# A change to a kernel

A Trainium2 kernel in Tile. Each change is traced through the code before it is run; then its result is given, and at the end why.

## The inputs

From the reference program:

~~~python
D_MODEL = 1024
BATCH = 1
SEQ = 256
DEPTH = 2
N_BRANCH = 4
BRANCH_WIDTH = 256
SGU_HEADS = 4
SGU_HEAD_DIM = BRANCH_WIDTH // SGU_HEADS
SGU_CHUNK = 128
CONV_WIDTH = 3
POOL_WINDOWS = (2, 4, 8, 16)
POOL_GROUPS = len(POOL_WINDOWS)
POOL_GROUP_DIM = BRANCH_WIDTH // POOL_GROUPS
GLA_HEADS = 4
GLA_DK = 32
GLA_DV = BRANCH_WIDTH // GLA_HEADS
GLA_RANK = 16
GLA_TAU = 16.0
GLA_CHUNK = 64
D_FF = 2816
N_EXPERTS = 8
TOP_K = 2
EPS = 1e-6
A_COLS = 2 * BRANCH_WIDTH
B_COLS = 3 * BRANCH_WIDTH
C_COLS = BRANCH_WIDTH
D_COLS = 2 * GLA_HEADS * GLA_DK + 2 * GLA_HEADS * GLA_DV + GLA_RANK
G_COLS = N_BRANCH * D_MODEL
IN_COLS = A_COLS + B_COLS + C_COLS + D_COLS + G_COLS
SPLITS = (A_COLS, A_COLS + B_COLS, A_COLS + B_COLS + C_COLS, A_COLS + B_COLS + C_COLS + D_COLS)
N_DENSE = (DEPTH + 1) // 2
N_MOE = DEPTH // 2
kernel_name = "hybrid_gated_multimixer_moe_trunk"
~~~

The reference program's inputs, by name, type and shape:

~~~text
x: float32 [1, 256, 1024]
norm_mix: float32 [2, 1024]
w_in: float32 [2, 1024, 6416]
b_gate: float32 [2, 4, 1024]
sgu_w: float32 [2, 4, 128, 128]
sgu_b: float32 [2, 4, 128]
sgu_norm: float32 [2, 256]
conv_w: float32 [2, 3, 256]
conv_b: float32 [2, 256]
pool_w: float32 [2, 4, 64, 64]
pool_scale: float32 [2, 256]
gla_wg2: float32 [2, 16, 128]
gla_bg: float32 [2, 128]
gla_norm: float32 [2, 64]
branch_proj: float32 [2, 4, 256, 1024]
w_out: float32 [2, 1024, 1024]
norm_ffn: float32 [2, 1024]
ffn_w1: float32 [1, 1024, 2816]
ffn_w3: float32 [1, 1024, 2816]
ffn_w2: float32 [1, 2816, 1024]
moe_router: float32 [1, 1024, 8]
moe_w1: float32 [1, 8, 1024, 2816]
moe_w3: float32 [1, 8, 1024, 2816]
moe_w2: float32 [1, 8, 2816, 1024]
final_norm: float32 [1024]
~~~

## The kernel

This version passes the check below. Parts that the changes do not touch are left out, as marked.

~~~python
from contextlib import ExitStack
import concourse.bass as bass
import concourse.tile as tile
from concourse import mybir
from concourse.masks import make_identity
from concourse._compat import with_exitstack
F32 = mybir.dt.float32
F32R = mybir.dt.float32r
BF16 = mybir.dt.bfloat16
I32 = mybir.dt.int32
AF = mybir.ActivationFunctionType
ALU = mybir.AluOpType
AX = mybir.AxisListType
P = 128
D = 1024
T = 256
NT = T // P
NK = D // P
L = 2
DFF = 2816
NE = 8
EPS = 1e-6
DK = 32
TAU_INV = 1.0 / 16.0
WINDOWS = (2, 4, 8, 16)
SGU_H = 4
COL_U, COL_V = 0, 256
COL_XIN, COL_GB, COL_GC = 512, 768, 1024
COL_Z = 1280
COL_QK, COL_GV, COL_GR, COL_GLR = 1536, 1792, 2048, 2304
COL_GATE = 2320
BRANCH_ORDER = (1, 2, 0, 3)
SLOTS = {
    "dense": {"raw": "ABCD", "hi": "EFGH", "lo": "IJKL"},
    "moe": {"raw": "ABCDHL", "hi": "EFG", "lo": "IJK"},
}
HOLD = 3
NTOK = 2
FT = DFF // P
CHUNKS = [(c, min(512, DFF - c)) for c in range(0, DFF, 512)]
PARAM_ROWS = (("b_gate", 32), ("conv_w", 6), ("conv_b", 2), ("pool_scale", 2), ("gla_bg", 1), ("sgu_b", 4))
NROW = L * sum(n for _, n in PARAM_ROWS)
class WeightStream:
    def __init__(self, nc, pool, plan, slots):
        self.nc, self.pool, self.plan = nc, pool, plan
        self.owner = {}
        self.where = []
        turn = {"raw": -1, "hi": -1, "lo": -1}
        for *_, phase in plan:
            now = {}
            for kind, names in slots[phase].items():
                turn[kind] = (turn[kind] + 1) % len(names)
                now[kind] = names[turn[kind]]
            self.where.append(now)
        self.raw, self.hi, self.lo = {}, {}, {}
        self.nload = self.nhi = self.nlo = self.nuse = self.done = 0
    def take(self, kind, j, dt):
        slot = self.where[j][kind]
        if slot in self.owner:
            k, n = self.owner[slot]
            if n >= (self.nlo if k == "raw" else self.done):
                return None
        self.owner[slot] = (kind, j)
        return self.pool.tile([P, 2048], dt, tag=slot, name=slot)
    def load(self, ahead=99):
        while self.nload < min(len(self.plan), self.nuse + ahead):
            _, ap, k, c, _ = self.plan[self.nload]
            t = self.take("raw", self.nload, F32)
            if t is None:
                return
            self.nc.sync.dma_start(t[:, : k * c].rearrange("p (k c) -> p k c", k=k), ap)
            self.raw[self.nload] = t
            self.nload += 1
    def split_hi(self):
        j = self.nhi
        if j >= self.nload:
            return False
        t = self.take("hi", j, F32R)
        if t is None:
            return False
        _, _, k, c, _ = self.plan[j]
        n = k * c
        self.nc.scalar.activation(t[:, :n], self.raw[j][:, :n], AF.Copy)
        self.hi[j] = t
        self.nhi += 1
        return True
    def split_lo(self, parts=1):
        j = self.nlo
        if j >= self.nhi:
            return False
        t = self.take("lo", j, F32R)
        if t is None:
            return False
        _, _, k, c, _ = self.plan[j]
        n = k * c // parts
        for i in range(parts):
            s = slice(i * n, (i + 1) * n)
            self.nc.vector.tensor_tensor(t[:, s], self.raw[j][:, s], self.hi[j][:, s].bitcast(F32), op=ALU.subtract)
        self.lo[j] = t
        del self.raw[j]
        self.nlo += 1
        self.load()
        return True
    def split(self, upto=10**9, parts=1):
        while self.nlo < min(upto, len(self.plan)):
            if not ((self.nhi > self.nlo or self.split_hi()) and self.split_lo(parts)):
                return
    def get_many(self, keys, ahead=True):
        self.done = self.nuse
        self.load()
        out = []
        for key in keys:
            i = self.nuse
            assert self.plan[i][0] == key, (self.plan[i][0], key)
            self.split(i + 1)
            assert self.nlo > i, key
            _, _, k, c, _ = self.plan[i]
            out.append(tuple(t.pop(i)[:, : k * c].rearrange("p (k c) -> p k c", k=k) for t in (self.hi, self.lo)))
            self.nuse += 1
        if ahead:
            self.split()
        return out
    def get(self, key):
        return self.get_many([key])[0]
class Trunk:
    def __init__(self, ctx, tc, a, layers=tuple(range(L)), parts=("mix", "ffn"), final=True):
        self.ctx, self.tc, self.nc, self.a = ctx, tc, tc.nc, a
        self.layers, self.parts, self.final = layers, parts, final
        nc = self.nc
        self.const = ctx.enter_context(tc.tile_pool(name="const", bufs=1))
        self.gainp = ctx.enter_context(tc.tile_pool(name="gain", bufs=1))
        self.wpool = ctx.enter_context(tc.tile_pool(name="wts", bufs=1))
        self.psum = ctx.enter_context(tc.tile_pool(name="psum", bufs=4, space=bass.MemoryType.PSUM))
        self.hpool = ExitStack()
        self.hT = self.hpool.enter_context(self.pool("hT", side="right"))
        self.ident = self.const.tile([P, P], F32, name="ident")
        make_identity(nc, self.ident)
        self.mhalf = self.const.tile([P, 8], F32, name="mhalf")
        nc.gpsimd.memset(self.mhalf, -0.5)
        self.ws = WeightStream(nc, self.wpool, self.plan(), SLOTS)
        x = a["x"].rearrange("b (t p) d -> p (b t) d", p=P)
        self.x = []
        for t in range(NT):
            xt = self.const.tile([P, D], F32, name=f"x{t}")
            nc.sync.dma_start(xt, x[:, t, :])
            self.x.append(xt)
            if t == 0:
                self.load_gain(a["norm_mix" if "mix" in parts else "norm_ffn"][layers[0]], nc.sync)
        self.ws.load()
        self.begin_norm()
        for t in range(NT):
            self.norm(t)
        self.ws.split()
    def pool(self, name, bufs=1, side=None):
        return self.tc.tile_pool(name=name, bufs=bufs, side=side, reuse_waits="tile")
    def mm(self, name="mm"):
        return self.psum.tile([P, 512], F32, tag="mm", name=name)
    def acc(self, name="acc"):
        return self.psum.tile([P, 512], F32, tag="acc", name=name)
    def plan(self):
        a, out = self.a, []
        def cols(w, c0, n):
            return w[:, c0 : c0 + n].rearrange("(k p) c -> p k c", p=P)
        def rows(w, k0, nk, c0, n):
            return w[k0 * P : (k0 + nk) * P, c0 : c0 + n].rearrange("(k p) c -> p k c", p=P)
        def add(key, ap, k, c, phase="dense"):
            out.append((key, ap, k, c, phase))
        for l in self.layers:
            if "mix" in self.parts:
                w = a["w_in"][l]
                for c0 in (COL_GV, COL_U, COL_V, COL_QK, COL_GR, COL_XIN, COL_GC, COL_GB, COL_Z):
                    add(("in", l, c0), cols(w, c0, 256), 8, 256)
                for i in BRANCH_ORDER:
                    add(("proj", l, i), rows(a["branch_proj"][l, i], 0, 2, 0, D), 2, D)
                    for j in range(4):
                        add(("gate", l, i, j), cols(w, COL_GATE + i * D + j * 256, 256), 8, 256)
                for k in range(4):
                    add(("out", l, k), rows(a["w_out"][l], 2 * k, 2, 0, D), 2, D)
            if "ffn" not in self.parts:
                continue
            i = l // 2
            if l % 2 == 0:
                def w2(j):
                    add(("w2", l, j), rows(a["ffn_w2"][i], 2 * j, 2, 0, D), 2, D)
                nj = FT // 2
                for j in range(nj):
                    add(("w1", l, j), cols(a["ffn_w1"][i], j * 256, 256), 8, 256)
                    add(("w3", l, j), cols(a["ffn_w3"][i], j * 256, 256), 8, 256)
                    if 1 <= j < nj - 2:
                        w2(j - 1)
                for j in range(nj - 3, nj):
                    w2(j)
            else:
                steps = [(e, c) for e in range(NE) for c in range(len(CHUNKS))]
                for s in range(len(steps) + 1):
                    if s < len(steps):
                        e, c = steps[s]
                        c0, n = CHUNKS[c]
                        nk = 2048 // n
                        for nm in ("w1", "w3"):
                            for k in range(NK // nk):
                                add((nm, l, e, c, k), rows(a["moe_" + nm][i, e], k * nk, nk, c0, n), nk, n, "moe")
                    if s >= 1:
                        e, c = steps[s - 1]
                        c0, n = CHUNKS[c]
                        for k in range(n // 256):
                            add(("w2", l, e, c, k), rows(a["moe_w2"][i, e], c0 // P + 2 * k, 2, 0, D), 2, D, "moe")
        return out
    def bcast(self, t, src, n, eng=None):
        (eng or self.nc.gpsimd).dma_start(t, bass.AP(tensor=src.tensor, offset=src.offset, ap=[[0, P], [1, n]]))
    def load_gain(self, src, eng=None):
        self.gain = self.gainp.tile([P, D], F32, tag="gain", name="gain")
        self.bcast(self.gain, src, D, eng)
    def setup_mix(self):
        nc, a, c = self.nc, self.a, self.mconst
        stage = c.tile([NROW, P], F32, name="stage")
        r = 0
        self.row = {}
        for name, n in PARAM_ROWS:
            src = a[name].rearrange({2: "l (c p) -> (l c) p", 3: "l i (c p) -> (l i c) p"}[len(a[name].shape)], p=P)
            nc.sync.dma_start(stage[r : r + L * n, :], src)
            self.row[name] = (r, n)
            r += L * n
        self.glr_raw = c.tile([P, NK, 16], F32, name="glr_raw")
        self.wg2 = c.tile([16, P], F32, name="wg2")
        self.sguw = c.tile([P, SGU_H, P], F32, name="sguw")
        self.poolw = c.tile([P, 2, P], F32, name="poolw")
        nc.gpsimd.memset(self.poolw, 0.0)
        self.sgun = c.tile([P, 256], F32, name="sgun")
        self.glan = c.tile([P, 64], F32, name="glan")
        self.load_mix(self.layers[0], nc.sync)
        self.cols = c.tile([P, NROW], F32, name="cols")
        ps = self.acc("colps")
        nc.tensor.transpose(ps[:, :NROW], stage, self.ident[:NROW, :NROW])
        nc.vector.tensor_copy(self.cols, ps[:, :NROW])
        reset = c.tile([P, T], F32, name="reset")
# ... lines 237 to 239 left out
        ones = c.tile([P, T], F32, name="ones")
        nc.vector.memset(ones, 1.0)
        self.ones = ones
        hmask = c.tile([P, T], F32, name="hmask")
# ... lines 244 to 247 left out
        cm = c.tile([P, P], F32, name="cmf")
# ... lines 249 to 251 left out
        cmask = c.tile([P, P], I32, name="cmask")
        nc.vector.tensor_copy(cmask, cm)
        self.cmask = cmask
        self.invc = c.tile([P, 2, T], F32, name="invc")
        with self.pool("count") as cp:
            pos_i = cp.tile([P, T], I32, name="pos_i")
            nc.gpsimd.iota(pos_i, pattern=[[1, T]], base=1, channel_multiplier=0)
            pos = cp.tile([P, T], F32, name="pos")
            nc.vector.tensor_copy(pos, pos_i)
            for g, w in enumerate(WINDOWS):
                q = (g % 2) * 64
                nc.vector.tensor_scalar(self.invc[q : q + 64, g // 2, :], pos[q : q + 64, :], float(w), None, op0=ALU.min)
        nc.vector.reciprocal(self.invc, self.invc)
        self.kim = c.tile([P, 4, T], F32, name="kim")
        nc.gpsimd.memset(self.kim, 0.0)
        self.sc = [c.tile([P, 4, P], F32, name=f"sc{t}") for t in range(NT)]
        self.kez = [c.tile([P, 2, P], F32, name=f"kez{t}") for t in range(NT)]
# ... lines 269 to 271 left out
        self.qd = c.tile([P, 8, 64], F32, name="qd")
        nc.gpsimd.memset(self.qd, 0.0)
        self.csum = c.tile([P, 2, 16 + T], F32, name="csum")
        nc.gpsimd.memset(self.csum, 0.0)
        self.ypad = c.tile([P, 2, 2 + T], F32, name="ypad")
        nc.gpsimd.memset(self.ypad, 0.0)
    def load_mix(self, l, eng):
        a = self.a
        eng.dma_start(self.glr_raw, a["w_in"][l, :, COL_GLR : COL_GLR + 16].rearrange("(k p) c -> p k c", p=P))
        eng.dma_start(self.wg2, a["gla_wg2"][l])
        eng.dma_start(self.sguw, a["sgu_w"][l].rearrange("h t s -> t h s"))
        self.bcast(self.sgun, a["sgu_norm"][l], 256, eng)
        self.bcast(self.glan, a["gla_norm"][l], 64, eng)
        for g in range(4):
            q = (g % 2) * 64
            eng.dma_start(self.poolw[q : q + 64, g // 2, q : q + 64], a["pool_w"][l, g])
    def col(self, l, name, i=0):
        r, n = self.row[name]
        return self.cols[:, r + l * n + i : r + l * n + i + 1]
    def hilo(self, hi, lo, src, scale=None):
        nc = self.nc
        if scale is None:
            nc.scalar.activation(hi, src, AF.Copy)
            nc.vector.tensor_tensor(lo, src, hi.bitcast(F32), op=ALU.subtract)
        else:
            nc.scalar.activation(hi, src, AF.Copy, scale=scale)
            nc.vector.scalar_tensor_tensor(lo, src, scale, hi.bitcast(F32), op0=ALU.mult, op1=ALU.subtract)
    def rstd(self, pool, ms, n, scale):
        nc = self.nc
        t = pool.tile([P, n], F32, tag="rstd", name="rstd")
        nc.vector.tensor_scalar(t, ms, scale, EPS, op0=ALU.mult, op1=ALU.add)
        r = pool.tile([P, n], F32, tag="rstd2", name="rstd2")
        nc.gpsimd.tensor_tensor(r, t, self.mhalf[:, :n], op=ALU.pow)
        return r
    def square(self, t, c, out, ms):
        s = slice(c * 512, (c + 1) * 512)
        self.nc.scalar.activation(out[:, s], self.x[t][:, s], AF.Square, accum_out=ms[:, c : c + 1])
    def mean_to_rstd(self, pool, ms):
        nc = self.nc
        m = pool.tile([P, 1], F32, tag="msum", name="msum", bufs=2)
        nc.vector.tensor_scalar(m, ms[:, 0:1], ms[:, 1:2], None, op0=ALU.add)
        return self.rstd(pool, m, 1, 1.0 / D)
    def scale_tile(self, t, c, r, out):
        s = slice(c * 512, (c + 1) * 512)
        self.nc.vector.scalar_tensor_tensor(out[:, s], self.x[t][:, s], r, self.gain[:, s], op0=ALU.mult, op1=ALU.mult)
    def new_ms(self, pool):
        return pool.tile([P, 2], F32, tag="ms", name="ms", bufs=2)
    def begin_norm(self):
        self.npool = ExitStack()
        self.np = self.npool.enter_context(self.pool("norm", side="right"))
        self.h = tuple(self.hT.tile([P, NK, T], F32R, tag=f"hT{n}", name=f"hT{n}") for n in ("hi", "lo"))
        self.htok = [self.np.tile([P, D], F32, name=f"h{t}") for t in range(NT)]
    def norm(self, t, ms=None):
        nc = self.nc
        h = self.htok[t]
        if ms is None:
            ms = self.new_ms(self.np)
            for c in range(2):
                self.square(t, c, h, ms)
        r = self.mean_to_rstd(self.np, ms)
        banks = []
        for c in range(2):
            self.scale_tile(t, c, r, h)
            ps = self.mm("hps")
            for k in range(4):
                nc.tensor.transpose(ps[:, k * P : (k + 1) * P], h[:, (4 * c + k) * P : (4 * c + k + 1) * P], self.ident)
            banks.append(ps)
        part = [(slice(None), slice(4 * c, 4 * c + 4), slice(t * P, (t + 1) * P)) for c in range(2)]
        for c in range(2):
            nc.scalar.activation(self.h[0][part[c]], banks[c].rearrange("p (k c) -> p k c", k=4), AF.Copy)
        for c in range(2):
            nc.vector.tensor_tensor(
                self.h[1][part[c]], banks[c].rearrange("p (k c) -> p k c", k=4), self.h[0][part[c]].bitcast(F32), op=ALU.subtract
            )
    def transition(self, banks, group):
        ws = self.ws
        self.begin_norm()
        with self.tc.manual_schedule():
            ms = [self.new_ms(self.np) for _ in range(NT)]
            def finish(t, c):
                group(t, c)
                self.add_x(banks, t, c)
                self.square(t, c, self.htok[t], ms[t])
            finish(0, 0)
            finish(0, 1)
            ws.split_hi()
            group(1, 0)
            self.norm(0, ms[0])
            self.add_x(banks, 1, 0)
            self.square(1, 0, self.htok[1], ms[1])
            ws.split_lo()
            finish(1, 1)
        self.norm(1, ms[1])
    def end_norm(self, next_src):
        self.npool.close()
        self.load_gain(next_src)
    def prod(self, ps, lhs, rhs, ks, start=True, stop=True):
        nc = self.nc
        steps = [(i, j, k) for i, j in ((0, 0), (1, 0), (0, 1)) for k in ks]
        for n, (i, j, k) in enumerate(steps):
            nc.tensor.matmul(ps, lhs(i, k), rhs(j, k), start=start and n == 0, stop=stop and n == len(steps) - 1)
    def feat(self, h, w, nk=NK, ps=None):
        if ps is None:
            ps = self.mm()
        for c in range(2):
            self.prod(ps[:, c * T : (c + 1) * T], lambda i, k: w[i][:, k, c * P : (c + 1) * P], lambda j, k: h[j][:, k, :], range(nk))
        return ps
    def tok(self, h, w):
        ps = self.mm()
        for t in range(NT):
            self.prod(ps[:, t * T : (t + 1) * T], lambda i, k: h[i][:, k, t * P : (t + 1) * P], lambda j, k: w[j][:, k, :], range(NK))
        return ps
    def head_norm(self, pool, dst, src, g):
        nc = self.nc
        sq = pool.tile([P, 512], F32, tag="hn_sq", name="hn_sq")
        nc.vector.tensor_tensor(sq, src, src, op=ALU.mult)
        ms = pool.tile([P, 8], F32, tag="hn_ms", name="hn_ms")
        nc.vector.tensor_reduce(ms, sq.rearrange("p (h d) -> p h d", d=64), op=ALU.add, axis=AX.X)
        r = self.rstd(pool, ms, 8, 1.0 / 64)
        nc.vector.tensor_tensor(
            dst.rearrange("p (h d) -> p h d", d=64),
            src.rearrange("p (h d) -> p h d", d=64),
            r[:, :, None].to_broadcast([P, 8, 64]),
            op=ALU.mult,
        )
        if g is not None:
            nc.vector.tensor_tensor(
                dst.rearrange("p (t c) -> p t c", t=NT),
                dst.rearrange("p (t c) -> p t c", t=NT),
                g[:, None, :].to_broadcast([P, NT, T]),
                op=ALU.mult,
            )
    def to_features(self, pool, name, src):
        return self.pair(pool, name, self.transposed(src, self.acc("trps")))
    def transposed(self, src, ps):
        psv = ps.rearrange("p (k t) -> p k t", k=2)
        for t in range(NT):
            for k in range(2):
                self.nc.tensor.transpose(
                    psv[:, k, t * P : (t + 1) * P], src[:, t * T + k * P : t * T + (k + 1) * P], self.ident
                )
        return psv
    def pair(self, pool, name, src, scale=None):
        hi = pool.tile([P, 2, T], F32R, name=name + "_hi")
        lo = pool.tile([P, 2, T], F32R, name=name + "_lo")
        if scale is None:
            self.hilo(hi, lo, src)
        else:
            for k in range(2):
                self.hilo(hi[:, k, :], lo[:, k, :], src[:, k, :], scale[k])
        return hi, lo
    def mixer(self, l, next_gain):
        nc = self.nc
        self.end_norm(next_gain)
        if l == self.layers[0]:
            self.setup_mix()
        with self.pool(f"mix{l}") as yp:
            y = self.branches(l, yp, self.h)
            if l + 1 in self.layers:
                self.load_mix(l + 1, nc.gpsimd)
            with self.pool(f"merged{l}") as op:
                self.merge(l, op, self.h, y)
    def branches(self, l, yp, h):
        nc, ws = self.nc, self.ws
        with self.pool(f"br{l}") as mp:
            gh = mp.tile([P, NK, 16], F32R, name="glr_hi")
            gl = mp.tile([P, NK, 16], F32R, name="glr_lo")
            self.hilo(gh, gl, self.glr_raw)
            v_tok = mp.tile([P, 512], F32, name="v_tok")
            nc.scalar.activation(v_tok, self.tok(h, ws.get(("in", l, COL_GV))), AF.Copy)
            u = mp.tile([P, 512], F32, name="u")
            nc.scalar.activation(u, self.tok(h, ws.get(("in", l, COL_U))), AF.Gelu_apprx_tanh)
            sv = mp.tile([P, 512], F32, name="sv")
            nc.scalar.activation(sv, self.tok(h, ws.get(("in", l, COL_V))), AF.Gelu_apprx_tanh)
            wq = ws.get(("in", l, COL_QK))
            psg = self.acc("psg")
            self.prod(psg[:16, :T], lambda i, k: (gh, gl)[i][:, k, :], lambda j, k: h[j][:, k, :], range(NK))
            glr = mp.tile([16, T], F32, name="glr")
            nc.scalar.activation(glr, psg[:16, :T], AF.Copy)
            psqk = self.feat(h, wq)
            psy = self.acc("psy")
            nc.tensor.matmul(psy[:, :T], self.wg2, glr, start=True, stop=True)
            gbg = self.col(l, "gla_bg")
            yv = mp.tile([P, T], F32, name="yv")
            nc.vector.tensor_scalar(yv, psy[:, :T], gbg, None, op0=ALU.add)
            ab = mp.tile([P, T], F32, name="ab")
            nc.scalar.activation(ab, yv, AF.Abs)
            nc.scalar.activation(ab, ab, AF.Exp, scale=-1.0)
            nc.scalar.activation(ab, ab, AF.Ln, bias=1.0)
            lg = mp.tile([P, T], F32, name="lg")
            nc.vector.scalar_tensor_tensor(lg, yv, 0.0, ab, op0=ALU.min, op1=ALU.subtract)
            cum = mp.tile([P, T], F32, name="cum")
            nc.vector.tensor_tensor_scan(cum, self.reset, lg, 0.0, op0=ALU.mult, op1=ALU.add)
            last = mp.tile([P, 4], F32, name="last")
            nc.vector.tensor_scalar(last, cum.rearrange("p (n c) -> p n c", c=64)[:, :, 63], TAU_INV, None, op0=ALU.mult)
            e1 = mp.tile([P, T], F32, tag="yv", name="e1")
            nc.scalar.activation(e1, cum, AF.Exp, scale=TAU_INV)
            e2 = mp.tile([P, T], F32, tag="ab", name="e2")
            nc.scalar.activation(e2, cum, AF.Exp, scale=-TAU_INV)
            dec = mp.tile([P, 4], F32, name="dec")
            nc.scalar.activation(dec, last, AF.Exp)
            ke = mp.tile([P, T], F32, name="ke")
            for n in range(4):
                s = slice(n * 64, (n + 1) * 64)
                nc.scalar.activation(ke[:, s], cum[:, s], AF.Exp, bias=last[:, n : n + 1], scale=-TAU_INV)
            nc.vector.scalar_tensor_tensor(
# ... lines 478 to 484 left out
            for hh in range(4):
                s = slice(hh * 32, (hh + 1) * 32)
                nc.vector.tensor_tensor(self.kim[s, hh, :], psqk[s, T:], e2[s, :], op=ALU.mult)
            nc.vector.tensor_tensor(ke, psqk[:, T:], ke, op=ALU.mult)
            rs = mp.tile([P, 512], F32, name="rs")
# ... lines 490 to 498 left out
            wt = mp.tile([P, SGU_H, P], F32, name="wt")
# ... lines 500 to 504 left out
            for hh in range(SGU_H):
                nc.tensor.transpose(ps[:, hh * P : (hh + 1) * P], self.sguw[:, hh, :], self.ident)
            nc.scalar.activation(wt, ps, AF.Copy)
            psm = self.acc("psm")
            for hh in range(SGU_H):
# ... lines 510 to 516 left out
            for hh in range(SGU_H):
                s = slice(hh * 64, (hh + 1) * 64)
                nc.vector.scalar_tensor_tensor(
                    u.rearrange("p (t c) -> p t c", t=NT)[:, :, s],
# ... lines 521 to 527 left out
            xin = mp.tile([P, 512], F32, name="xin")
            nc.scalar.activation(xin, self.feat(h, ws.get(("in", l, COL_XIN))), AF.Copy)
            psc = self.feat(h, ws.get(("in", l, COL_GC)))
            nc.vector.tensor_tensor(
                self.ypad[:, :, 2:], psc.rearrange("p (k t) -> p k t", k=2), xin.rearrange("p (k t) -> p k t", k=2), op=ALU.mult
            )
            cv = mp.tile([P, 2, T], F32, tag="xin", name="cv")
# ... lines 535 to 544 left out
            o = mp.tile([P, 512], F32, tag="sv", name="o")
# ... lines 546 to 560 left out
            for t in range(NT):
                po = pso[:, t * T : (t + 1) * T]
                first = True
                for j in range(2):
                    st = states[2 * t + j]
                    if st is None:
                        continue
                    nc.tensor.matmul(po, self.qd[:, 4 * t + j : 4 * t + j + 2, :], st, start=first, stop=False)
                    first = False
                for hh in range(4):
# ... lines 571 to 573 left out
                    )
            nc.scalar.activation(o, pso, AF.Copy)
            self.head_norm(mp, o, o, None)
            nc.vector.tensor_tensor(o, o, rs, op=ALU.mult)
            y[3] = self.to_features(yp, "yd", o)
            psz = self.feat(h, ws.get(("in", l, COL_Z)))
            z = mp.tile([P, 2, T], F32, name="z")
            nc.scalar.activation(z, psz.rearrange("p (k t) -> p k t", k=2), AF.Copy)
            pl = mp.tile([P, 2, T], F32, name="pl")
            for k in range(2):
                nc.vector.tensor_tensor_scan(self.csum[:, k, 16:], self.ones, z[:, k, :], 0.0, op0=ALU.mult, op1=ALU.add)
            for g, w in enumerate(WINDOWS):
                s = slice((g % 2) * 64, (g % 2) * 64 + 64)
                nc.vector.tensor_tensor(
                    pl[s, g // 2, :], self.csum[s, g // 2, 16:], self.csum[s, g // 2, 16 - w : 16 - w + T], op=ALU.subtract
                )
            nc.vector.tensor_tensor(pl, pl, self.invc, op=ALU.mult)
            nc.vector.tensor_tensor(pl, pl, z, op=ALU.subtract)
            psp = self.acc("psp")
            for k in range(2):
# ... lines 594 to 598 left out
    def merge(self, l, op, h, y):
        nc, ws = self.nc, self.ws
        mh = op.tile([P, NK, T], F32R, name="mg_hi")
        ml = op.tile([P, NK, T], F32R, name="mg_lo")
        with self.pool(f"merge{l}") as mp:
            merged = mp.tile([P, NK, T], F32, name="merged")
            for n, i in enumerate(BRANCH_ORDER):
                wp = ws.get(("proj", l, i))
                pr = []
                for j in range(4):
                    pr.append(self.feat(y[i], tuple(w[:, :, j * 256 : (j + 1) * 256] for w in wp), 2, self.acc("pr")))
                for j in range(4):
                    psg = self.feat(h, ws.get(("gate", l, i, j)))
                    sg = mp.tile([P, 512], F32, tag="sg", name="sg", bufs=2)
                    for c in range(2):
                        s = slice(c * T, (c + 1) * T)
                        nc.scalar.activation(sg[:, s], psg[:, s], AF.Sigmoid, bias=self.col(l, "b_gate", i * 8 + 2 * j + c))
                    m = merged[:, 2 * j : 2 * j + 2, :]
                    mf = m.rearrange("p k t -> p (k t)")
                    if n == 0:
                        nc.vector.tensor_tensor(mf, pr[j], sg, op=ALU.mult)
                    else:
                        nc.vector.tensor_tensor(sg, pr[j], sg, op=ALU.mult)
                        nc.vector.tensor_tensor(mf, mf, sg, op=ALU.add)
                    if n == 3:
                        self.hilo(mh[:, 2 * j : 2 * j + 2, :], ml[:, 2 * j : 2 * j + 2, :], m)
        banks = self.out_banks()
        for k in range(4 - HOLD):
            (w,) = self.ws.get_many([("out", l, k)])
            for t in range(NT):
                self.down(banks, t, (mh, ml), 2 * k, w, k == 0, False)
        rest = range(4 - HOLD, 4)
        ws = self.ws.get_many([("out", l, k) for k in rest], False)
        def group(t, c):
            for k, w in zip(rest, ws):
                self.down_half(banks, t, c, (mh, ml), 2 * k, w, k == 0, k == 3)
        self.transition(banks, group)
    def gla_states(self, pool, ke, v_tok, dec):
        nc = self.nc
        ps = self.acc("keps")
        for t in range(NT):
            nc.tensor.transpose(ps[:, t * P : (t + 1) * P], ke[:, t * P : (t + 1) * P], self.ident)
        for t in range(NT):
            for j in range(2):
                s = slice(j * 64, (j + 1) * 64)
                nc.vector.tensor_copy(self.kez[t][s, j, :], ps[s, t * P : (t + 1) * P])
        states = [None]
        for n in range(3):
# ... lines 647 to 651 left out
            st = pool.tile([P, T], F32, name=f"state{n}")
# ... lines 653 to 657 left out
    def out_banks(self):
        return [[self.acc("ops") for _ in range(2)] for _ in range(NT)]
    def down(self, banks, t, act, k0, w, start, stop):
        for c in range(2):
            self.down_half(banks, t, c, act, k0, w, start, stop)
    def down_half(self, banks, t, c, act, k0, w, start, stop):
        self.prod(
            banks[t][c],
            lambda i, k: act[i][:, k0 + k, t * P : (t + 1) * P],
            lambda j, k: w[j][:, k, c * 512 : (c + 1) * 512],
            range(2), start=start, stop=stop,
        )
    def add_x(self, banks, t, c):
        xs = self.x[t][:, c * 512 : (c + 1) * 512]
        self.nc.vector.tensor_tensor(xs, xs, banks[t][c], op=ALU.add)
    def ffn(self, l, next_gain):
        nc, ws = self.nc, self.ws
        self.end_norm(next_gain)
        h = self.h
        with self.pool(f"ffn{l}") as fp:
            banks = self.out_banks()
            nj = FT // 2
            acts = {}
            def up(j):
                f = self.tok if j < NTOK else self.feat
                psa = f(h, ws.get(("w1", l, j)))
                s = fp.tile([P, 512], F32, tag="s", name="s", bufs=2)
                nc.scalar.activation(s, psa, AF.Silu)
                psb = f(h, ws.get(("w3", l, j)))
                nc.vector.tensor_tensor(s, psb, s, op=ALU.mult)
                sv = self.transposed(s, self.mm("sT")) if j < NTOK else s.rearrange("p (k t) -> p k t", k=2)
                hi = fp.tile([P, 2, T], F32R, tag="ah", name="ah", bufs=3)
                lo = fp.tile([P, 2, T], F32R, tag="al", name="al", bufs=3)
                self.hilo(hi, lo, sv)
                acts[j] = (hi, lo)
            for j in range(nj):
                up(j)
                if 1 <= j < nj - 2:
                    w = ws.get(("w2", l, j - 1))
                    for t in range(NT):
                        self.down(banks, t, acts[j - 1], 0, w, j == 1, False)
            w = ws.get_many([("w2", l, j) for j in range(nj - 3, nj)], False)
            def group(t, c):
                for n in range(3):
                    self.down_half(banks, t, c, acts[nj - 3 + n], 0, w[n], False, n == 2)
            self.transition(banks, group)
    def setup_moe(self, l):
        nc, a, c = self.nc, self.a, self.const
        self.router = c.tile([P, NK, NE], F32, name="router")
        nc.gpsimd.dma_start(self.router, a["moe_router"][l // 2].rearrange("(k p) e -> p k e", p=P))
        ii = c.tile([P, P], I32, name="slot_i")
        nc.gpsimd.iota(ii, pattern=[[1, P]], base=0, channel_multiplier=0)
        self.slots = c.tile([P, P], F32, name="slots")
        nc.vector.tensor_copy(self.slots, ii)
        self.rev = c.tile([P, NE], F32, name="rev")
        nc.vector.tensor_scalar(self.rev, self.slots[:, :NE], -1.0, float(NE), op0=ALU.mult, op1=ALU.add)
        self.onesb = c.tile([P, P], BF16, name="onesb")
        nc.vector.memset(self.onesb, 1.0)
        self.before = c.tile([P, P], BF16, name="before")
# ... lines 717 to 719 left out
    def first_max(self, pool, v, name):
        nc = self.nc
        full = [P, NT, NE]
        top = pool.tile([P, NT], F32, name=name + "_v")
        nc.vector.tensor_reduce(top, v, op=ALU.max, axis=AX.X)
        m = pool.tile(full, F32, name=name + "_m")
        nc.vector.tensor_tensor(m, v, top[:, :, None].to_broadcast(full), op=ALU.is_equal)
        nc.vector.tensor_tensor(m, m, self.rev[:, None, :].to_broadcast(full), op=ALU.mult)
        key = pool.tile([P, NT], F32, name=name + "_k")
        nc.vector.tensor_reduce(key, m, op=ALU.max, axis=AX.X)
        nc.vector.tensor_tensor(m, m, key[:, :, None].to_broadcast(full), op=ALU.is_equal)
        return top, m
    def route(self, mp, rp, h):
        nc = self.nc
        full = [P, NT, NE]
        rh = rp.tile([P, NK, NE], F32R, name="r_hi")
        rl = rp.tile([P, NK, NE], F32R, name="r_lo")
        self.hilo(rh, rl, self.router)
        ps = self.acc("lgps")
        self.prod(ps[:NE, :T], lambda i, k: (rh, rl)[i][:, k, :], lambda j, k: h[j][:, k, :], range(NK))
        lgt = rp.tile([NE, T], F32, name="lgt")
        nc.vector.tensor_copy(lgt, ps[:NE, :T])
        ps = self.acc("lgtps")
        for t in range(NT):
            nc.tensor.transpose(ps[:, t * NE : (t + 1) * NE], lgt[:, t * P : (t + 1) * P], self.ident[:NE, :NE])
        lg = rp.tile(full, F32, name="lg")
        nc.vector.tensor_copy(lg, ps[:, : NT * NE].rearrange("p (t e) -> p t e", t=NT))
        v1, m1 = self.first_max(rp, lg, "top1")
        rest = rp.tile(full, F32, name="rest")
        nc.vector.scalar_tensor_tensor(rest, m1, -3.0e38, lg, op0=ALU.mult, op1=ALU.add)
        v2, m2 = self.first_max(rp, rest, "top2")
        sel = rp.tile(full, F32, name="sel")
        nc.vector.tensor_tensor(sel, m1, m2, op=ALU.add)
        selb = rp.tile(full, BF16, name="selb")
        nc.vector.tensor_copy(selb, sel)
        e2 = rp.tile([P, NT], F32, name="e2")
        nc.vector.tensor_tensor(e2, v2, v1, op=ALU.subtract)
        nc.scalar.activation(e2, e2, AF.Exp)
        w1 = rp.tile([P, NT], F32, name="w1")
        nc.vector.tensor_scalar(w1, e2, 1.0, None, op0=ALU.add)
        nc.vector.reciprocal(w1, w1)
        w2 = rp.tile([P, NT], F32, name="w2")
        nc.vector.tensor_tensor(w2, e2, w1, op=ALU.mult)
        cw = mp.tile(full, F32, name="cw")
# ... lines 764 to 766 left out
        ps = self.acc("posps")
# ... lines 768 to 772 left out
        pos = mp.tile(full, F32, name="pos")
# ... lines 774 to 777 left out
        cnt = mp.tile([P, 1], F32, name="cnt")
        nc.vector.tensor_reduce(cnt, ps[:, NT * NE : 3 * NE], op=ALU.max, axis=AX.X)
        cnti = mp.tile([P, 1], I32, name="cnti")
        nc.vector.tensor_copy(cnti, cnt)
        return cw, pos, cnti
    def moe(self, l, next_gain):
        nc, ws = self.nc, self.ws
        with self.pool("moe") as mp:
            th = mp.tile([P, NT, D], F32R, name="t_hi")
            tl = mp.tile([P, NT, D], F32R, name="t_lo")
            with self.pool("route") as rp:
                cw, pos, cnti = self.route(mp, rp, self.h)
            for t in range(NT):
                self.hilo(th[:, t, :], tl[:, t, :], self.htok[t])
            self.end_norm(next_gain)
            self.hpool.close()
            with self.pool("experts") as ep:
                self.experts(l, ep, th, tl, cw, pos)
            self.overflow(l, th, tl, cw, pos, cnti)
    def experts(self, l, ep, th, tl, cw, pos):
        nc, ws = self.nc, self.ws
        cw2 = ep.tile([P, NT, NE, 2], F32R, name="cw2")
# ... lines 800 to 802 left out
        for t in range(NT):
            pt = ep.tile(full, F32R, name=f"pick{t}")
            nc.vector.tensor_tensor(
                pt, self.slots[:, None, :].to_broadcast(full), pos[:, t, :, None].to_broadcast(full), op=ALU.is_equal
            )
            pick.append(pt)
        xe = {}
        def gather(pair):
            for e in (2 * pair, 2 * pair + 1):
                xe[e] = tuple(ep.tile([P, NK, P], F32R, tag=f"xe{n}", name=f"xe{n}", bufs=3) for n in ("h", "l"))
            for d0 in range(0, NK, 2):
                ps = self.mm("gps")
                for d in range(2):
                    o = ps[:, d * T : (d + 1) * T]
                    s = slice((d0 + d) * P, (d0 + d + 1) * P)
                    for n, (t, src) in enumerate((t, src) for t in range(NT) for src in (th, tl)):
                        nc.tensor.matmul(o, src[:, t, s], pick[t][:, 2 * pair : 2 * pair + 2, :], start=n == 0, stop=n == 3)
                pv = ps.rearrange("p (d e s) -> p d e s", d=2, e=2)
                for e in range(2):
                    hi, lo = xe[2 * pair + e]
                    self.hilo(hi[:, d0 : d0 + 2, :], lo[:, d0 : d0 + 2, :], pv[:, :, e, :])
        gather(0)
        put = ep.tile([P, NE, T], F32R, name="put")
        for e in range(0, NE, 2):
            ps = self.mm("putps")
            for j in range(2):
                for t in range(NT):
                    nc.tensor.transpose(
                        ps[:, j * T + t * P : j * T + (t + 1) * P], pick[t][:, e + j, :].bitcast(F32), self.ident
                    )
            nc.scalar.activation(put[:, e : e + 2, :], ps.rearrange("p (e t) -> p e t", e=2), AF.Copy)
        ps = self.mm("wslps")
        for e in range(NE):
            for t in range(NT):
                nc.tensor.matmul(ps[:, 2 * e : 2 * e + 2], pick[t][:, e, :], cw2[:, t, e, :], start=t == 0, stop=t == NT - 1)
        wsl = ep.tile([P, NE], F32, name="wsl")
        nc.vector.tensor_reduce(wsl, ps[:, : 2 * NE].rearrange("p (e j) -> p e j", j=2), op=ALU.add, axis=AX.X)
        steps = [(e, c) for e in range(NE) for c in range(len(CHUNKS))]
        acts, ys = {}, {}
        for s in range(len(steps) + 1):
            if s < len(steps):
                e, c = steps[s]
                c0, n = CHUNKS[c]
                nk = 2048 // n
                xv = xe[e]
                outs = []
                for nm in ("w1", "w3"):
                    ps = self.mm(nm)
                    nt = NK // nk
                    for k0 in range(nt):
                        w = ws.get((nm, l, e, c, k0))
                        self.prod(
                            ps[:, :n], lambda i, k: xv[i][:, k0 * nk + k, :], lambda j, k: w[j][:, k, :],
                            range(nk), start=k0 == 0, stop=k0 == nt - 1,
                        )
                    outs.append(ps)
                g = ep.tile([P, 512], F32, tag="g", name="g", bufs=2)
# ... lines 860 to 863 left out
            if s < len(steps):
# ... lines 865 to 868 left out
                ah = ep.tile([P, 4, P], F32R, tag="ah", name="ah", bufs=2)
                al = ep.tile([P, 4, P], F32R, tag="al", name="al", bufs=2)
                self.hilo(ah[:, :nf, :], al[:, :nf, :], ps[:, :n].rearrange("p (f s) -> p f s", f=nf))
                acts[s] = (ah, al)
                if e % 2 == 1 and c == 2 and e + 1 < NE:
                    gather(e // 2 + 1)
    def expert_down(self, l, ep, e, c, act, ys, wsl, put):
        nc, ws = self.nc, self.ws
# ... lines 877 to 890 left out
        yh = ep.tile([P, D], F32R, tag="yh", name="yh", bufs=2)
        yl = ep.tile([P, D], F32R, tag="yl", name="yl", bufs=2)
# ... lines 893 to 903 left out
    def overflow(self, l, th, tl, cw, pos, cnti):
        nc, tc, a = self.nc, self.tc, self.a
        i = l // 2
        cnt = nc.values_load(cnti[0:1, 0:1], min_val=0, max_val=T)
        with tc.If(cnt > P):
            with self.pool("over") as op:
                hf = op.tile([P, NT, D], F32, name="hf")
                nc.vector.tensor_tensor(hf, th.bitcast(F32), tl.bitcast(F32), op=ALU.add)
                slots = op.tile([P, P], F32, name="slots2")
                nc.vector.tensor_scalar(slots, self.slots, float(P), None, op0=ALU.add)
                with tc.For_i(0, NE, 1) as e:
                    self.overflow_expert(i, e, op, hf, slots, cw, pos)
    def overflow_expert(self, i, e, op, hf, slots, cw, pos):
        nc, a = self.nc, self.a
        pe = op.tile([P, NT, 1], F32, name="pe")
        nc.vector.tensor_copy(pe, pos[:, :, bass.ds(e, 1)])
        ce = op.tile([P, NT, 1], F32, name="ce")
        nc.vector.tensor_copy(ce, cw[:, :, bass.ds(e, 1)])
        pick = op.tile([P, NT, P], F32, name="pick2")
        for t in range(NT):
            nc.vector.tensor_scalar(pick[:, t, :], slots, pe[:, t, :], None, op0=ALU.is_equal)
        xe = op.tile([P, NK, P], F32, name="xe2")
# ... lines 926 to 930 left out
        ps = self.mm("ov")
        for t in range(NT):
            nc.tensor.matmul(ps[:, 0:1], pick[:, t, :], ce[:, t, :], start=t == 0, stop=t == NT - 1)
        wsl = op.tile([P, 1], F32, name="wsl2")
        nc.vector.tensor_copy(wsl, ps[:, 0:1])
        ps = self.mm("ov")
        for t in range(NT):
            nc.tensor.transpose(ps[:, t * P : (t + 1) * P], pick[:, t, :], self.ident)
        put = op.tile([P, T], F32, name="put2")
        nc.vector.tensor_copy(put, ps[:, :T])
        turn = iter(range(10**6))
        def load(src):
            t = self.wpool.tile([P, 2048], F32, tag="ABCD"[next(turn) % 4], name="ovw")
            nc.sync.dma_start(t.rearrange("p (k c) -> p k c", c=src.shape[-1]), src)
            return t.rearrange("p (k c) -> p k c", c=src.shape[-1])
        y = [self.acc("ovy") for _ in range(2)]
        for j in range(FT // 2):
# ... lines 948 to 954 left out
            g = op.tile([P, T], F32, tag="g2", name="g2", bufs=2)
# ... lines 956 to 960 left out
            at = op.tile([P, 2, P], F32, tag="at", name="at", bufs=2)
# ... lines 962 to 969 left out
        ysb = op.tile([P, D], F32, name="ysb")
# ... lines 971 to 978 left out
    def finish(self):
        nc = self.nc
        out = self.a["out"].rearrange("b (t p) d -> p (b t) d", p=P)
        if not self.final:
            for t in range(NT):
                nc.sync.dma_start(out[:, t, :], self.x[t])
            return
        with self.pool("fin", 2) as fp:
            for t in range(NT):
                o = fp.tile([P, D], F32, tag="fo", name="fo")
                ms = self.new_ms(fp)
                for c in range(2):
                    self.square(t, c, o, ms)
                r = self.mean_to_rstd(fp, ms)
                for c in range(2):
                    self.scale_tile(t, c, r, o)
                nc.sync.dma_start(out[:, t, :], o)
# ... lines 996 to 1011 left out
_INS = [
# ... lines 1013 to 1017 left out
def kernel_body(ctx, tc, a):
    Trunk(ctx, tc, a).build()
def kernel(**inputs):
# ... lines 1021 to 1025 left out
    for name in _INS:
        v = np.ascontiguousarray(inputs[name])
        arrays[f"in_{name}_dram"] = v
        aps[name] = nc.dram_tensor(f"in_{name}_dram", v.shape, mybir.dt.from_np(v.dtype), kind="ExternalInput").ap()
    shape = arrays["in_x_dram"].shape
    aps["out"] = nc.dram_tensor("out_0_dram", shape, F32, kind="ExternalOutput").ap()
# ... lines 1032 to 1036 left out
~~~

## The check

Each version is built for the chip and then run in the instruction-level simulator with its race detector on. The run must end, and the outputs must be finite and agree with the reference within bounds. A version can fail by a data race, a semaphore race, a deadlock, NaN or inf, wrong values, a read of memory that it has not written, or a refusal by the build. The simulator fills memory that was never written with NaN and refuses most reads of bytes that still belong to an earlier tile. Tile gives a tile its slot at its first write; tiles of one tag take their slots in the order in which the code first writes them, while other ready work may be reordered; a deadlock over slots is found when the kernel is built. The race detector takes semaphore waits and drains, with what follows from them, as order. Queue order serves between TensorE's matmuls and transposes, except in the row-tile case below; on another engine it does not order a compute instruction's write after an earlier compute instruction's read, whatever the distance. It also counts as data races, when nothing orders them, two engines on one PSUM bank and 32-partition quadrant, reads included; two matmuls from different row tiles of one tiling mode into one bank and quadrant; and two Pool instructions in which different Q7 cores both read or both write the same 16 partitions, the cores being counted from each operand's start partition. A wait on an engine's compute instruction covers its earlier compute instructions. Most reads of SBUF or PSUM bytes last written under another tensor's name are refused, padding included.

## Change 1, to the kernel above

~~~diff
--- before.py
+++ after.py
@@ -41,8 +41,9 @@
 PARAM_ROWS = (("b_gate", 32), ("conv_w", 6), ("conv_b", 2), ("pool_scale", 2), ("gla_bg", 1), ("sgu_b", 4))
 NROW = L * sum(n for _, n in PARAM_ROWS)
 class WeightStream:
-    def __init__(self, nc, pool, plan, slots):
-        self.nc, self.pool, self.plan = nc, pool, plan
+    def __init__(self, tc, pool, plan, slots):
+        self.tc, self.nc, self.pool, self.plan = tc, tc.nc, pool, plan
+        self.gate = []
         self.owner = {}
         self.where = []
         turn = {"raw": -1, "hi": -1, "lo": -1}
@@ -84,7 +85,9 @@
         self.hi[j] = t
         self.nhi += 1
         return True
-    def split_lo(self, parts=1):
+    def release(self):
+        self.done = self.nuse
+    def split_lo(self, parts=1, between=None):
         j = self.nlo
         if j >= self.nhi:
             return False
@@ -96,12 +99,22 @@
         for i in range(parts):
             s = slice(i * n, (i + 1) * n)
             self.nc.vector.tensor_tensor(t[:, s], self.raw[j][:, s], self.hi[j][:, s].bitcast(F32), op=ALU.subtract)
+            if i == 0 and between is not None:
+                between()
         self.lo[j] = t
         del self.raw[j]
         self.nlo += 1
         self.load()
         return True
     def split(self, upto=10**9, parts=1):
+        if self.nlo >= min(upto, len(self.plan)):
+            return
+        with ExitStack() as gate:
+            for ins in self.gate:
+                gate.enter_context(self.tc.issue_after(ins.ins))
+            self.gate = []
+            self.split_all(upto, parts)
+    def split_all(self, upto, parts):
         while self.nlo < min(upto, len(self.plan)):
             if not ((self.nhi > self.nlo or self.split_hi()) and self.split_lo(parts)):
                 return
@@ -137,7 +150,7 @@
         make_identity(nc, self.ident)
         self.mhalf = self.const.tile([P, 8], F32, name="mhalf")
         nc.gpsimd.memset(self.mhalf, -0.5)
-        self.ws = WeightStream(nc, self.wpool, self.plan(), SLOTS)
+        self.ws = WeightStream(tc, self.wpool, self.plan(), SLOTS)
         x = a["x"].rearrange("b (t p) d -> p (b t) d", p=P)
         self.x = []
         for t in range(NT):
@@ -319,7 +332,7 @@
     def begin_norm(self):
         self.npool = ExitStack()
         self.np = self.npool.enter_context(self.pool("norm", side="right"))
-        self.h = tuple(self.hT.tile([P, NK, T], F32R, tag=f"hT{n}", name=f"hT{n}") for n in ("hi", "lo"))
+        self.h = tuple(self.hT.tile([P, NT, NK, P], F32R, tag=f"hT{n}", name=f"hT{n}") for n in ("hi", "lo"))
         self.htok = [self.np.tile([P, D], F32, name=f"h{t}") for t in range(NT)]
     def norm(self, t, ms=None):
         nc = self.nc
@@ -336,13 +349,12 @@
             for k in range(4):
                 nc.tensor.transpose(ps[:, k * P : (k + 1) * P], h[:, (4 * c + k) * P : (4 * c + k + 1) * P], self.ident)
             banks.append(ps)
-        part = [(slice(None), slice(4 * c, 4 * c + 4), slice(t * P, (t + 1) * P)) for c in range(2)]
+        hi, lo = ([x[:, t, 4 * c : 4 * c + 4, :].rearrange("p k c -> p (k c)") for c in range(2)] for x in self.h)
         for c in range(2):
-            nc.scalar.activation(self.h[0][part[c]], banks[c].rearrange("p (k c) -> p k c", k=4), AF.Copy)
+            act = nc.scalar.activation(hi[c], banks[c], AF.Copy)
         for c in range(2):
-            nc.vector.tensor_tensor(
-                self.h[1][part[c]], banks[c].rearrange("p (k c) -> p k c", k=4), self.h[0][part[c]].bitcast(F32), op=ALU.subtract
-            )
+            dve = nc.vector.tensor_tensor(lo[c], banks[c], hi[c].bitcast(F32), op=ALU.subtract)
+        return act, dve
     def transition(self, banks, group):
         ws = self.ws
         self.begin_norm()
@@ -359,9 +371,15 @@
             self.norm(0, ms[0])
             self.add_x(banks, 1, 0)
             self.square(1, 0, self.htok[1], ms[1])
+            group(1, 1)
+            ws.release()
+            ws.split_hi()
             ws.split_lo()
-            finish(1, 1)
-        self.norm(1, ms[1])
+        with self.tc.manual_schedule(engines={mybir.EngineType.Activation, mybir.EngineType.DVE}):
+            self.add_x(banks, 1, 1)
+            self.square(1, 1, self.htok[1], ms[1])
+            if not ws.split_lo(2, lambda: ws.gate.extend(self.norm(1, ms[1]))):
+                ws.gate.extend(self.norm(1, ms[1]))
     def end_norm(self, next_src):
         self.npool.close()
         self.load_gain(next_src)
@@ -373,13 +391,17 @@
     def feat(self, h, w, nk=NK, ps=None):
         if ps is None:
             ps = self.mm()
+        if nk == NK:
+            out, rhs = ps.rearrange("p (c t q) -> p c t q", c=2, t=NT), lambda j, k: h[j][:, :, k, :]
+        else:
+            out, rhs = ps.rearrange("p (c t) -> p c t", c=2), lambda j, k: h[j][:, k, :]
         for c in range(2):
-            self.prod(ps[:, c * T : (c + 1) * T], lambda i, k: w[i][:, k, c * P : (c + 1) * P], lambda j, k: h[j][:, k, :], range(nk))
+            self.prod(out[:, c], lambda i, k: w[i][:, k, c * P : (c + 1) * P], rhs, range(nk))
         return ps
     def tok(self, h, w):
         ps = self.mm()
         for t in range(NT):
-            self.prod(ps[:, t * T : (t + 1) * T], lambda i, k: h[i][:, k, t * P : (t + 1) * P], lambda j, k: w[j][:, k, :], range(NK))
+            self.prod(ps[:, t * T : (t + 1) * T], lambda i, k: h[i][:, t, k, :], lambda j, k: w[j][:, k, :], range(NK))
         return ps
     def head_norm(self, pool, dst, src, g):
         nc = self.nc
@@ -445,7 +467,9 @@
             nc.scalar.activation(sv, self.tok(h, ws.get(("in", l, COL_V))), AF.Gelu_apprx_tanh)
             wq = ws.get(("in", l, COL_QK))
             psg = self.acc("psg")
-            self.prod(psg[:16, :T], lambda i, k: (gh, gl)[i][:, k, :], lambda j, k: h[j][:, k, :], range(NK))
+            self.prod(
+                psg[:16, :T].rearrange("p (t q) -> p t q", t=NT), lambda i, k: (gh, gl)[i][:, k, :], lambda j, k: h[j][:, :, k, :], range(NK)
+            )
             glr = mp.tile([16, T], F32, name="glr")
             nc.scalar.activation(glr, psg[:16, :T], AF.Copy)
             psqk = self.feat(h, wq)
@@ -736,7 +760,9 @@
         rl = rp.tile([P, NK, NE], F32R, name="r_lo")
         self.hilo(rh, rl, self.router)
         ps = self.acc("lgps")
-        self.prod(ps[:NE, :T], lambda i, k: (rh, rl)[i][:, k, :], lambda j, k: h[j][:, k, :], range(NK))
+        self.prod(
+            ps[:NE, :T].rearrange("p (t q) -> p t q", t=NT), lambda i, k: (rh, rl)[i][:, k, :], lambda j, k: h[j][:, :, k, :], range(NK)
+        )
         lgt = rp.tile([NE, T], F32, name="lgt")
         nc.vector.tensor_copy(lgt, ps[:NE, :T])
         ps = self.acc("lgtps")
~~~

### Trace

1. The hunks, in order.
 - `WeightStream.__init__` takes `tc`, and adds the list `gate`.
 - New `release` sets `done = nuse`. `split_lo` gains a `between` callback after its first part.
 - `split` enters `issue_after` for each gate entry, then calls `split_all` (the old loop).
 - The constructor call passes `tc`.
 - `begin_norm`: the `hT` tiles go from [P, NK, T] to [P, NT, NK, P], same tags and bytes.
 - `norm`: flat 512-column operands; it returns its last ScalarE and VectorE instructions.
 - `transition`: group(1, 1), release, one more `split_hi` and the `split_lo` in block one. A second manual block limited to ScalarE and VectorE holds add_x(1, 1), square, and `split_lo(2, norm)`.
 - `feat`, `tok`, the `psg` product and the router product index the new layout.

2. Layout of `hT`. For t=1, c=1 the write is `x[:, 1, 4:8, :]`, merged to 512 columns. Strides are 128 for k and 1 for c, so the merge is contiguous, at element 1024+512 of the row. Transpose k of bank c sits at `ps[:, k*P:(k+1)*P]` and holds feature block 4c+k for tokens of tile t. It lands at [t, 4c+k, :]. Together t=0..1 and c=0..1 cover all 2048 elements of both parts, so no unwritten byte is left. In the subtract, one input is the PSUM bank and the other is SBUF `hi[c]`, which keeps to one PSUM input.

3. Readers of `hT`. `tok` uses `h[i][:, t, k, :]`, a [128, 128] stationary operand. `feat` with nk == NK uses `h[j][:, :, k, :]`, a [128, 2, 128] operand with steps 1024 and 1. Its output is `out[:, c]`, [128, 2, 128] inside 256 columns of one bank. Column t*128+q of half c is token t*128+q, so the consumers' flat view of `ps` is unchanged. The output stays contiguous, and partitions come from dim 0 only, as the Trainium skill's SBUF page requires.

4. Does a caller reach the wrong branch of `feat`? The projection call passes nk=2 with `y[i]` of shape [P, 2, T], so it takes `h[j][:, k, :]` and [P, 2, T] outputs. Gate and input calls use the default NK with the new tile. `psg[:16, :T]` and `ps[:NE, :T]` are rearranged to (2, 128), matching `h[j][:, :, k, :]`. The MoE's `th`/`tl` come from `htok`, not `hT`. Parts of branches are unprinted; the visible pattern there goes through `tok`/`feat`.

5. Does `release` free weights that are still to be read? At the end of `merge`, `get_many` for k=1..3 sets `done` to the nuse before those three, then nuse grows by 3. The four group calls are the only readers, and group(1, 1) is traced before `ws.release()`. Every key below nuse has had its last read traced, so `take` may hand out those slots; Tile waits for the matmuls. The ffn tail, w2 j=8..10, has the same shape.

6. Trips through the stream, dense. Let next j = nuse after the three.
 - hi has 4 slots: three held, and the fourth belonged to key j-4 < done, so the first `split_hi` takes j.
 - After release the second `split_hi` takes the slot of key j-3, if raw j+1 is loaded. `split_lo` does j.
 - In block two `split_lo(2, ...)` does j+1: n = 2048//2 = 1024, part 0, norm, part 1. `self.raw[j]` and `self.hi[j]` remain until then, and nothing in norm touches the stream. `load()` comes after part 1, with nlo advanced.

7. Trips into the MoE phase, where hi has only EFG. The first `split_hi` may find its slot held by one of the three keys and return False. After release the second one takes j, and `split_lo` takes j. Then nlo == nhi, so `split_lo(2, ...)` returns False before calling `between`, and the fallback runs norm once. Can norm run twice or never? A True return always ran i == 0, and a False return always precedes the loop, so exactly once. Raw loads into H or L pass `take` only when the old hi/lo owner is below `done`, which step 5 covers.

8. Can the manual order lock up?
 - Block one, ScalarE: square(1, 0), then `split_hi` j+1, which needs the slot's matmuls; PE has group(1, 1) ahead without any dependence on that copy.
 - Block two, VectorE: add_x, part 0, sum, rstd input, two scales, two subtracts, part 1. ScalarE: square(1, 1), two copies.
 - The Pool `pow` waits on VectorE's rstd input and feeds the scales; PE transposes wait on the scales; copies wait on transposes; subtracts wait on copies. No arrow runs back, since part 0 needs raw j+1, its hi and, for its lo slot, the matmuls of the group calls, all issued earlier.
 - Raw j+1's load waits on an older subtract, itself earlier in VectorE order.

9. PSUM and small tags. `hps` needs two `mm` tiles for t=0 and two for t=1, against 4 bufs. The four `acc` banks are read by add_x before anything reuses them; add_x(1, 1) only moves into block two, after group(1, 1). `rstd` and `rstd2` have one slot each: norm(1)'s writes wait on norm(0)'s reads, all earlier in VectorE order. `ms[1]` gets column 0 in block one and column 1 in block two, before norm's sum.

10. Gate. Norm returns `(act, dve)`, and `extend` adds both. The first later split that has work enters `issue_after` for each. Are its edges able to form a cycle? The edges run from later split instructions on the same engine to norm's last copy and subtract, and step 8 shows those do not wait on later splits. The early return in `split` keeps the gate until then. NoSync edges remove no semaphore; data waits remain Tile's. In the constructor norm's result is dropped and the gate is empty, which is harmless. Whether `.ins` and `engines=` have exactly these forms is not shown; the page for `issue_after` takes an instruction, which fits.

11. Does `begin_norm` reuse `hT` too early? The old tile's last readers, gate or w1/w3 products, are traced before `transition`. The new first write in norm(0) waits for them. `htok` is written by square, then by scale, and read by the transposes; the pool closes in `end_norm`, after both blocks.

12. Weighing: no certain fault was found. The riskiest new access is the `hi` copy of j+1 into a slot just released by `ws.release()`; it is closed by `group(1, 1)` traced on the line before. Residual risk lies in the builder's scheduling of the engine-limited manual block and the gate edges. The forecast is that the version passes.

Verdict before the run: it passes the check (chance of passing: 80 in 100).

### Result

The version passed the check.

## Why change 1 passed

A near version read memory that it had not written, or went out of bounds:

~~~text
RuntimeError: Attempt to read data for sbuf tensor hThi_6041 (id: 536) accessed memory that's potentially conflicting with
  - hThi_3926 (line 335, id: 362)
~~~

From that version to this one:

~~~diff
--- before.py
+++ after.py
@@ -379,5 +379,6 @@
             self.add_x(banks, 1, 1)
             self.square(1, 1, self.htok[1], ms[1])
-            ws.split_lo(2, lambda: ws.gate.extend(self.norm(1, ms[1])))
+            if not ws.split_lo(2, lambda: ws.gate.extend(self.norm(1, ms[1]))):
+                ws.gate.extend(self.norm(1, ms[1]))
     def end_norm(self, next_src):
         self.npool.close()
~~~

The easiest place to break is the second manual block of `transition`. There `self.norm(1, ms[1])`, the only writer of the t=1 half of the new `hThi` and `hTlo` tiles, is handed to `split_lo` as a callback. `split_lo` calls `between()` only inside its part loop; the early exits `if j >= self.nhi: return False` and `if t is None: return False` skip it. Both kinds of trip are possible: with a weight already split to hi, the callback runs after part 0; with `nlo` equal to `nhi`, or no free lo slot, nothing runs.

The line that keeps it right is `if not ws.split_lo(...)`, followed by `ws.gate.extend(self.norm(1, ms[1]))`. A True return has passed i == 0, a False return comes before the loop, so norm runs exactly once.

The near version lacked that test. Where `split_lo` returned False, norm(1) was never traced and half of the new `hT` tile stayed unwritten. Its message fits: a read of `hThi_6041` met bytes still belonging to `hThi_3926`, an earlier tile of the same tag. Which transition it was, the message does not say; likely the one into the MoE layer, where hi has the three slots "EFG".

On a chip. No chip run of this version is shown, and a pass in the simulator leaves that open.

The trace in hindsight. The forecast was right. Step 7 decided it: it named the False return of `split_lo`, and asked whether norm could run twice or never, closing it with the fallback; the near version's message confirms that this path is reached. Step 6 asserted that j+1 is split in block two, and step 7 that the MoE case takes the fallback; which transition did so is not printed. The pass settles step 10's doubt on the forms `.ins` and `engines=`, and step 12's on the build of the engine-limited manual block. Step 4 left unprinted lines of `branches` open; the pass settles that for these inputs. One detail of step 9 is false: norm(0)'s read of `rstd` is not in VectorE order, since it is the Pool `pow`, `nc.gpsimd.tensor_tensor(r, t, self.mhalf[:, :n], op=ALU.pow)`. It does no harm, because norm(0)'s scales on VectorE wait for that `pow` and come before norm(1)'s write of `rstd`.

To carry over. When a required write is moved into a callback of a helper that can return early, trace each early return and check that the caller still issues the write exactly once before the tile is read.
